# A change to a kernel

A Trainium2 kernel in raw Bass. Each change is traced through the code before it is run; then its result is given, and at the end why.

## The inputs

From the reference program:

~~~python
D_MODEL = 1024
BATCH = 1
SEQ = 512
DEPTH = 1
D_CONV = D_MODEL
CONV_K = 3
HEAD_DIM = 64
N_HEADS = D_MODEL // HEAD_DIM
N_KV_HEADS = 4
GROUP = N_HEADS // N_KV_HEADS
D_ATTN = N_HEADS * HEAD_DIM
D_KV = N_KV_HEADS * HEAD_DIM
WINDOW = 128
BLOCK = 128
ROPE_THETA = 10000.0
D_FF = 2816
N_MOD = 9
EPS = 1e-6
ADA_INIT = 0.5
NEG_INF = -1e30
IN_SPLITS = [D_CONV, D_CONV, D_CONV, D_ATTN, D_KV, D_KV, D_MODEL, D_MODEL]
IN_OFFSETS = [int(o) for o in np.cumsum(IN_SPLITS)[:-1]]
D_IN = int(sum(IN_SPLITS))
MEM_LEN = 256
MIX_WIDTH = D_MODEL
HGRN_WIDTH = MIX_WIDTH // 2
MLSTM_WIDTH = MIX_WIDTH - HGRN_WIDTH
HGRN_HEADS = 4
HGRN_HEAD_DIM = HGRN_WIDTH // HGRN_HEADS
MLSTM_HEADS = 4
MLSTM_HEAD_DIM = MLSTM_WIDTH // MLSTM_HEADS
CONV_WIDTH = 5
XATTN_HEADS = 4
XATTN_HEAD_DIM = D_MODEL // XATTN_HEADS
D_FF_2 = 4 * D_MODEL
CHUNK = 64
NORM_EPS = 1e-6
MLSTM_FGATE_BIAS = 3.0
D_IN_2 = 5 * HGRN_WIDTH + 4 * MLSTM_WIDTH + 4 * MLSTM_HEADS
_drawn_inputs = setup_inputs
def setup_inputs(seed=0):
    out = dict(first_inputs(seed))
    for name, value in second_inputs(seed + 1).items():
        if name != "x":
            out[name + "_2"] = value
    return out
def setup_inputs(seed=0):
    import zlib
    import numpy as np
    out = dict(_drawn_inputs(seed))
    spreads = {}
    factors = {'g_ffn1': 5.853,
     'sinks': 8.0,
     'g_ffn2': 6.203,
     'norm_xattn_2': 8.0,
     'norm_mem_2': 7.83,
     'hgrn_norm_2': 2.776,
     'mlstm_conv_b_2': 8.0,
     'mlstm_norm_2': 3.161,
     'norm_mlp_2': 6.451}
    for name, (base, spread) in spreads.items():
        noise = np.random.default_rng([zlib.crc32(name.encode()), seed]).standard_normal(out[name].shape)
        drawn = base * np.exp(spread * noise) if base else spread * noise
        out[name] = __import__('jax').numpy.asarray(drawn.astype(out[name].dtype))
    for name, factor in factors.items():
        out[name] = (out[name] * factor).astype(out[name].dtype)
    return out
~~~

## The kernel

This version passes the check below. Parts that the changes do not touch are left out, as marked.

~~~python
import math
from contextlib import ExitStack
import numpy as np
import concourse.bass as bass
from concourse import mybir
ALU = mybir.AluOpType
ACT = mybir.ActivationFunctionType
AX_X = mybir.AxisListType.X
F32 = mybir.dt.float32
F32R = mybir.dt.float32r
U8 = mybir.dt.uint8
P = 128
S = 512
D = 1024
DC = D // P
# ... lines 16 to 18 left out
N_ADA = N_MOD * DC
# ... lines 20 to 34 left out
V_FFN_LEN = 2 * (FF // P) + len(FF_PARTS) * DC
# ... lines 36 to 38 left out
V_MIX = V_FFN1 + V_FFN_LEN
# ... lines 40 to 42 left out
V_WO = V_AP + 16
V_FFN = (V_FFN1, V_WO + DC)
V_GATE = V_FFN[1] + V_FFN_LEN
# ... lines 46 to 54 left out
ADA_PART = (16, 36, 56, 72)
LATE_TILES = range(ADA_PART[3] - ADA_TAIL, N_ADA)
# ... lines 57 to 62 left out
def raw_of(v):
    if v < V_FFN1:
        return v
    if v >= V_MIX:
        return v + LATE_TILES[0] - ADA_HEAD_N
    part = (v - V_FFN1) // 24
    base, k, gu = V_FFN1 + PART_LEN * part, v - V_FFN1 - 24 * part, 2 * FF_PARTS[part]
    if part == 2 and k >= gu:
        return base + gu + k
    return base + 2 * k if k < gu + ADA_TAIL else base + gu + ADA_TAIL + k
def raw_of_ada(a):
    part = sum(a >= start for start in ADA_PART[1:])
    base, k, gu = V_FFN1 + PART_LEN * part, a - ADA_PART[part], 2 * FF_PARTS[part]
    return base + 2 * k + 1
def tail_tile(part, c, shift=0):
    k = c - shift
    return ADA_PART[part + 1] - ADA_TAIL + k if part < 2 and 0 <= k < ADA_TAIL else None
def step_of(a):
    return a - ADA_HEAD_N
def chunks_of(v):
    return FF_PARTS[2] if any(base + 60 <= v < base + V_FFN_LEN for base in V_FFN) else DC
# ... lines 84 to 86 left out
N_MEM, N_FFN1, N_MIX, N_FFN2, N_FINAL, N_XATTN, N_MLP, N_OUT, N_MIX2 = range(9)
GAIN = {N_FFN1: 0, N_MIX: 1, N_FFN2: 2, N_FINAL: 3, N_MIX2: 4, N_MEM: 5, N_XATTN: 6, N_MLP: 7, N_OUT: 8}
def columns(*names):
    at, where = 0, {}
    for name, n in names:
        where[name] = at
        at += n
    return where, at
VEC, N_VEC = columns(("c", DC), ("b_ada", N_ADA), ("gain", 9 * DC), ("conv_w", 3 * DC), ("b_in", 36), ("b_gate", 2),
                     ("lb", 8), ("hgrn_g", NH2), ("mconv_w", 5 * DC), ("mconv_b", DC), ("mlstm_g", NH2),
                     ("sinks", N_Q))
CON, N_CON = columns(("ident", P), ("ones", P), ("rot", P), ("tri", 2 * P), ("win", 2 * P), ("sel", 8 * P))
SUM, NEG_MAX, SINK, DEN, RDEN, ROW_MAX = range(6)
def build(nc, x_in, mem_in, vec_in, con_in, rope_in, mask_in, w8_in, w6_in, out):
# ... lines 101 to 106 stand in the diff
        raw = [sb(f"raw{i}", [P, DC * P]) for i in range(4)]
        whi = [sb(f"whi{i}", [P, DC * P], F32R) for i in range(2)]
        wlo = [sb(f"wlo{i}", [P, DC * P], F32R) for i in range(2)]
        xT = sb("xT", [P, DC, S])
# ... lines 111 to 119 left out
        mods = sb("mods", [P, N_ADA])
# ... lines 121 to 131 left out
        shift_col = sb("shift_col", [P, 2, 2])
        stat = sb("stat", [P, 2, 6, 4])
        acol = sb("acol", [P, 2, NB, 8])
        square = [sb(f"square{i}", [P, S]) for i in range(2)]
        square_sum = sb("square_sum", [P, S])
        rstd = sb("rstd", [P, S])
        normed = [sb(f"normed{i}", [P, S]) for i in range(2)]
# ... lines 139 to 145 stand in the diff
            n = int(np.prod(shape))
            assert at[0] + n <= WORK, (at, n)
            a = work[:, at[0]:at[0] + n]
            at[0] += n
            return a.rearrange("p (a b) -> p a b", b=shape[1]) if len(shape) == 2 else a
        qT = place(DC, S)
        kT = place(2, S)
        v_tok = place(NB, N_KV * HD)
# ... lines 154 to 159 stand in the diff
        probT = place(2, S)
        late_tile = [t.rearrange("p a b -> p (a b)") for t in (rope, kT, v_tok, probT)]
        rope_a, rope_b = prob[0], prob[1]
        mask_f32 = qT[:, 0:4, :].rearrange("p a b -> p (a b)")[:, 0:2 * LEVELS * P]
        mask_f32 = mask_f32.rearrange("p (a b) -> p a b", b=P)
        at[0] = 0
        hg = [{n: place(S) for n in ("q", "f0", "k0", "f1", "k1", "g", "v")} for _ in range(2)]
        q_fwd = place(S)
        fprod = [place(S) for _ in range(2)]
        scT = place(NB * (S + P))
        ml = [{"q": place(S + 4), "k": place(S + 4), "v": place(NB, P + 1), "o": place(S)} for _ in range(2)]
        gate_rows = place(S)
        floor_col = place(2 * NB * 8)
        den_col, den_max, square_col = place(2 * NB), place(2 * NB), place(NB)
        fsq_sum, fsq = q_fwd, fprod
        assert at[0] <= WORK
        at[0] = 0
        neg_m = place(2, S)
        ml_dm = place(2, S)
        ml_qk = [(place(S), place(S)), None]
        at[0] = 7 * S
        sT = [None, place(NB * (NB + 1) * P)]
        at[0] = 13 * S
        sT[0] = place(NB * (NB + 1) * P)
        tok = place(NB, P)
        at[0] += S
        ml_qk[1] = (place(S), place(S))
        assert at[0] <= 14 * S + 3 * S + NB * (S + P)
        rows_hbm = nc.dram_tensor("rows_hbm", (2, NB, S), F32)
        at[0] = 7 * S
        row = {n: place(S) for n in ("ig", "z", "t", "lf", "cum0", "cum1", "turn")}
        at[0] = 0
        at[0] = 2 * LEVELS * P
        mem_rstd = place(MEM)
        at[0] = 4 * S
# ... lines 195 to 199 left out
        at[0] = 25 * S
# ... lines 201 to 204 left out
        head_tile += [gated_in[:, i:i + D] for i in (0, 2 * S)]
        ident = con[:, CON["ident"]:CON["ident"] + P]
        ones = con[:, CON["ones"]:CON["ones"] + P]
# ... lines 208 to 212 left out
        def mod(kind, c):
            return mods[:, kind * DC + c:kind * DC + c + 1]
        SH = {N_FFN1: 0, N_MIX: 3, N_FFN2: 6}
        def shift(n, c):
            return mod(SH[n], c) if n in SH else zero_col[:, 0:1]
# ... lines 218 to 222 left out
        landed = [sem(f"landed{i}") for i in range(4)]
        w_hi = sem("w_hi")
        w_split = sem("w_split")
# ... lines 226 to 232 left out
        setup_v = sem("setup_v")
        setup_a = sem("setup_a")
        mods_done = sem("mods_done")
        sq_done, sq_added, sum_done = sem("sq_done"), sem("sq_added"), sem("sum_done")
# ... lines 237 to 243 stand in the diff
        vT_done, vtok_done = sem("vT_done"), sem("vtok_done")
        conv_step, pad_done = sem("conv_step"), sem("pad_done")
        score_done, masked, row_max, neg_max = sem("score_done"), sem("masked"), sem("row_max"), sem("neg_max")
        sink_sum, exp_done, den_done, rden_done = sem("sink_sum"), sem("exp_done"), sem("den_done"), sem("rden_done")
# ... lines 248 to 269 left out
        HALF = (slice(0, S // 2), slice(S // 2, S))
        half_bank = (bank[(V_END - 1) % 2], bank[V_END % 2])
        block = ctx.enter_context(nc.Block())
        def x_ready(eng, n, c):
# ... lines 274 to 277 left out
            v = {N_MIX: V_MIX - DC, N_FFN2: V_WO, N_FINAL: V_GATE - DC, N_XATTN: V_WO2, N_MLP: V_XO,
# ... lines 279 to 282 left out
        def width(n):
            return MEM if n == N_MEM else S
        NORMED_AT = {N_MEM: 0, N_FFN1: 0, N_MIX: 8, N_FFN2: 16, N_FINAL: 24, N_XATTN: 32, N_MLP: 32, N_OUT: 32}
        def gain_col(n, c):
# ... lines 287 to 292 stand in the diff
            hi, lo = swiglu_buffers(n != N_FFN1)[0]
            return hi[:, c, :], lo[:, c, :]
        def h_out(n, c):
            return (mem_hi[:, c, :], mem_lo[:, c, :]) if n == N_MEM else (hhi[:, c, :], hlo[:, c, :])
        def view(first, *dims):
            return bass.AP(first.tensor, first.offset, [first.ap[0], *dims])
        def early_late(early, late, blk, at_, n):
            return view(early[:, at_:at_ + 1], [2 * blk, n], [late.offset - early.offset + blk, 2], [1, blk])
# ... lines 301 to 337 left out
        def _(sp):
            sp.dma_start(vec[:], vec_in).then_inc(small_in, 16)
            def load(u, w, kc=DC):
                src = w8_in if kc == DC else w6_in
                sp.dma_start(raw[u % 4][:, 0:kc * P], src[w]).then_inc(landed[u % 4], 16)
            user = {raw_of(v): (w_split, v + 1) for v in range(V_END)}
            user |= {raw_of_ada(a): (ada_step, DC * (step_of(a) + 1)) for a in range(ADA_HEAD_N, LATE_TILES[0])}
            def load_at(u, w, kc=DC):
                if u >= 4:
                    sp.wait_ge(*user[u - 4])
                load(u, w, kc)
            row0 = raw_of(V_MIX) + len(LATE_TILES) - DC
            gate0 = row0 + V_GATE - V_MIX - DC
            kv0 = gate0 + V_XQ - V_GATE
            def load_tile(a):
                b = a - HEAD_SLOTS
                if 0 <= b:
                    sp.wait_ge(ada_done, b + 1)
                sp.dma_start(head_tile[a % HEAD_SLOTS], w8_in[a]).then_inc(tile_landed[a % HEAD_SLOTS], 16)
# ... lines 357 to 361 left out
            for part, kc in enumerate(FF_PARTS):
                v0, a0 = V_FFN1 + 24 * part, ADA_PART[part]
                u0 = raw_of(v0)
                for k in range(8):
                    load_at(u0 + k, u0 + k)
                with sp.Fori(1, kc // 2) as i:
                    for k in range(4):
                        sp.wait_ge(w_split, v0 + k - 1 + 4 * i)
                        load(u0 + 2 * k, u0 + 2 * k + 8 * i)
                        sp.wait_ge(ada_step, DC * (step_of(a0) + k - 1) + 4 * DC * i)
                        load(u0 + 2 * k + 1, u0 + 2 * k + 1 + 8 * i)
                for c in range(DC):
                    u = raw_of(v0 + 2 * kc + c)
# ... lines 375 to 385 stand in the diff
                            sp.wait_ge(w_split, v0 + k - 3 + 4 * i)
                            load(raw_of(v0 + k), w0 + k + 4 * i, kc)
# ... lines 388 to 395 stand in the diff
            sp.wait_ge(stored, 16 * DC)
        @block.gpsimd
        def _(pool):
            n_con = CON["sel"]
# ... lines 400 to 413 left out
            def spread(h):
                first = rows_hbm[0, h:h + 1, :]
                return bass.AP(first.tensor, first.offset, [[0, P], [NB * S, 2], [1, S]])
            def add_squares(n):
                w = width(n)
                for c in range(1, DC - 1):
# ... lines 420 to 422 left out
                    nc.gpsimd.tensor_tensor(square_sum[:, 0:w], square_sum[:, 0:w], square[c % 2][:, 0:w],
                                            ALU.add).then_inc(sq_added, 1)
                    if n == N_FINAL:
# ... lines 426 to 428 left out
                        nc.gpsimd.tensor_tensor(fsq_sum, fsq_sum, fsq[c % 2], ALU.add).then_inc(fsq_added, 1)
# ... lines 430 to 439 left out
            for n in range(N_MIX, N_OUT + 1):
                if n == N_MIX:
# ... lines 442 to 449 left out
                if n == N_FFN2:
                    pool.wait_ge(pv_done, 16)
                    first = raw_of(V_FFN1 + 48) + 4 * FF_PARTS[2]
# ... lines 453 to 461 left out
                if n == N_MIX:
                    for j in range(10):
                        turn_halves(j)
        @block.scalar
        def _(act):
            nxt = [0]
            def split(v, dv=0, u=None, du=0):
# ... lines 469 to 482 stand in the diff
                    nxt[0] = v + 2
            def norm_square(n, c):
                w = width(n)
                x_ready(act, n, c)
# ... lines 487 to 492 left out
            def stats(n):
# ... lines 494 to 497 left out
                nc.scalar.activation(root, src, ACT.Ln, bias=eps_col[:, 0:1], scale=1.0 / D).then_inc(rstd_ln, 1)
# ... lines 499 to 505 left out
            def shifted_hi(n, c):
                act.wait_ge(normed_done, NORMED_AT[n] + c + 1)
                nc.scalar.activation(shifted_out(n, c)[0], normed[c % 2][:], ACT.Identity,
                                     bias=shift(n, c)).then_inc(h_hi, 1)
            def early_operand_hi(n, c):
                x_ready(act, n, c)
                nc.scalar.activation(ghi[:, c, :], xT[:, c, :], ACT.Identity, bias=zero_col[:, 0:1],
                                     scale=gain_col(n, c)).then_inc(early_hi, 1)
            def early_norm(n, v, takes):
# ... lines 515 to 533 stand in the diff
                nc.scalar.activation(t, t, func, bias=shift_col[:, EARLY[n], v % 2:v % 2 + 1]).then_inc(evac[v % 2], 1)
            def operand_hi(j, c):
                nc.scalar.activation(ghi[:, c, :], opnd[j % 2][:], ACT.Copy).then_inc(op_hi, 1)
            def evacuate(v, out_ap, func, bias=None, scale=1.0, n=S):
                b = bank[v % 2][:, 0:n]
                if bias is None:
# ... lines 540 to 542 left out
            def swiglu(f):
                base, j0 = V_FFN[f], J_FFN[f]
                for part, kc in enumerate(FF_PARTS):
                    v0, j1 = base + 24 * part, j0 + 8 * part
                    op = swiglu_buffers(f)[1][0]
                    def body(i, last, early=False):
                        ru = 2 if f == 0 else 1
                        for k in range(2):
                            v = v0 + 2 * k
                            if early and k == 0:
                                act.wait_ge(evac[1], (v + 1) // 2 + 1)
                                nc.scalar.activation(op[:, 0:1, :], opnd[0][:].unsqueeze(1), ACT.Copy).then_inc(op_hi, 1)
                                continue
                            if not early:
                                split(v + 1, i, raw_of(v + 1), ru * i)
                            if v == V_FFN1 and isinstance(i, int) and i == 0:
# ... lines 559 to 561 left out
                            if k == 0:
                                split(v + 2, i, raw_of(v + 2), ru * i)
                            elif not last:
                                split(v0, i + 1, raw_of(v0), ru * (i + 1))
# ... lines 566 to 573 left out
                            nc.scalar.activation(op[:, g, :], opnd[k][:].unsqueeze(1), ACT.Copy).then_inc(op_hi, 1)
# ... lines 575 to 578 left out
                    for c in range(DC):
                        split(v0 + 2 * kc + c + 1)
                        if part == 2 and c > 0:
                            if f == 1:
                                scaled_hi(N_FINAL, c - 1)
                            else:
                                act.wait_ge(mods_done, 8)
# ... lines 586 to 593 left out
            act.wait_ge(mods_done, 1)
# ... lines 595 to 618 left out
            def turned_values(c):
                act.wait_ge(xvT_done, c + 1)
                nc.scalar.activation(xv[:, :, c * P:(c + 1) * P],
                                     bank[2 + c % 2][:, 0:MEM].rearrange("p (a b) -> p a b", b=P),
                                     ACT.Copy).then_inc(xv_done, 1)
# ... lines 624 to 692 left out
            for i in range(16):
                units = slot_units(i)
                lo = 0 if i % 4 else P
# ... lines 696 to 704 left out
            for c in range(DC):
# ... lines 706 to 708 left out
                nc.scalar.activation(ghi[:, c, :], qT[:, c, :], ACT.Copy).then_inc(op_hi, 1)
            for c in range(2 * DC):
                gate_unit(V_AP + c, V_AP)
            for c in range(DC):
# ... lines 713 to 715 left out
                nc.scalar.activation(hhi[:, c, :], merged[:, c, :], ACT.Copy).then_inc(op_hi, 1)
            for c in range(DC):
                split_next(V_WO + c)
                if c > 0:
                    act.wait_ge(mods_done, 11)
# ... lines 721 to 728 left out
            nc.scalar.activation(rstd[:], bank[4][:], ACT.Ln, bias=eps2_col[:, 0:1], scale=1.0 / D).then_inc(fr_ln, 1)
            act.wait_ge(sum_done, N_FINAL + 1)
            nc.scalar.activation(square_sum[:], bank[5][:], ACT.Ln, bias=eps_col[:, 0:1],
                                 scale=1.0 / D).then_inc(rstd_ln, 1)
# ... lines 733 to 751 left out
            def group_values(v):
                if V_HG <= v < V_ML and (v - V_HG) % 5 == 3:
                    h = (v - V_HG) // 5
                    act.wait_ge(vT_done, 2 + h + 1)
                    nc.scalar.activation(hg[h % 2]["v"], bank[5][:], ACT.Copy).then_inc(vtok_done, 1)
                elif v >= V_ML and (v - V_ML) % 4 == 2:
# ... lines 758 to 761 left out
                    nc.scalar.activation(ml[h % 2]["v"][:, :, 0:P], bank[4][:].rearrange("p (b f) -> p b f", f=P),
                                         ACT.Copy).then_inc(vtok_done, 1)
# ... lines 764 to 802 left out
            def decays(h, first=0, last=NB):
# ... lines 804 to 807 left out
                for b in range(first, last):
                    for dr in range(2):
# ... lines 810 to 813 left out
                        lo, hi = ((b + 1) * P, S) if dr == 0 else (0, b * P)
# ... lines 815 to 852 left out
            def head_hi(h):
                act.wait_ge(op_src, h + 1)
                nc.scalar.activation(ghi[:, h, :], opnd[h % 2][:], ACT.Copy).then_inc(op_hi, 1)
            def take_scores(h, z, dst):
# ... lines 857 to 860 left out
                nc.scalar.activation(dst, src, ACT.Copy).then_inc(sc_taken, 1)
            def mix_keys(h, z):
# ... lines 863 to 870 left out
                nc.scalar.activation(view(k_mix[:, 0:1], [2 * blk, n], [blk, 2], [1, blk]),
                                     early_late(s["k0"], s["k1"], blk, 0, n), ACT.Copy).then_inc(mixed, 1)
# ... lines 873 to 964 left out
            for c in range(DC + 4):
# ... lines 966 to 974 left out
                if c >= 5 and c % 2 == 1:
                    act.wait_ge(pv_out, 16 + (c - 5) // 2 + 1)
                    for e in range(2):
                        nc.scalar.activation(ghi[:, c - 5 + e, :], xq[:, c - 5 + e, :], ACT.Copy).then_inc(op_hi, 1)
# ... lines 979 to 985 left out
            def mlp(i, last):
                for c in range(DC):
# ... lines 988 to 995 left out
                    nc.scalar.activation(ghi[:, c, :], opnd[c % 2][:], ACT.Copy).then_inc(op_hi, 1)
                for c in range(DC):
                    v = V_MLP + DC + c
                    if c < DC - 1 or not last:
                        split(v + 1, 4 * i, raw_of(v + 1), 4 * i)
# ... lines 1001 to 1007 left out
            for hf, cols in enumerate(HALF):
# ... lines 1009 to 1011 left out
                nc.scalar.activation(rstd[:, cols], bank[4 + hf][:, cols], ACT.Ln, bias=eps_col[:, 0:1],
                                     scale=1.0 / D).then_inc(half_ln, 1)
# ... lines 1014 to 1020 left out
        def _(dve):
            nxt = [0]
            def split(v, dv=0):
                kc = chunks_of(v)
                u = raw_of(v)
                dve.wait_ge(w_hi, v + 1 + 4 * dv)
                if isinstance(dv, int) and v + 4 * dv == V_GATE:
                    for src, dst in GATE_COLS:
                        ins = nc.vector.tensor_tensor(gate_cols(wlo[v % 2], dst), gate_cols(raw[u % 4], src),
# ... lines 1030 to 1037 stand in the diff
                    nxt[0] = v + 2
            def stt(out_ap, in0, scalar, in1, op0, op1):
                return nc.vector.scalar_tensor_tensor(out=out_ap, in0=in0, scalar=scalar, in1=in1, op0=op0, op1=op1)
            def early_operand_lo(n, c):
                dve.wait_ge(early_hi, DC * EARLY[n] + c + 1)
# ... lines 1043 to 1074 stand in the diff
            def norm_scale(n, c):
                dve.wait_ge(h_ready, H_AT[n] + max(c - 1, 0))
                stt(normed[c % 2][:], xT[:, c, :], gain_col(n, c), rstd[:], ALU.mult, ALU.mult).then_inc(normed_done, 1)
            def shifted_lo(n, c):
                dve.wait_ge(h_hi, H_AT[n] + c + 1)
                hi, lo = shifted_out(n, c)
                stt(lo, normed[c % 2][:], shift(n, c), hi.bitcast(F32), ALU.add, ALU.subtract).then_inc(h_ready, 1)
            def scaled_lo(n, c):
                scale = fin_mix[:, 0, c:c + 1] if n == N_FINAL else gain_col(n, c)
                dve.wait_ge(h_hi, H_AT[N_MIX2 if n == N_FINAL else n] + c + 1)
                hi, lo = h_out(n, c)
                stt(lo, norm_src(n, c), scale, hi.bitcast(F32), ALU.mult, ALU.subtract).then_inc(h_ready, 1)
            def operand_lo(j, c, src=None, bufs=None):
                hi, lo = bufs or (ghi, glo)
                dve.wait_ge(op_hi, j + 1)
                nc.vector.tensor_tensor(lo[:, c, :], opnd[j % 2][:] if src is None else src,
                                        hi[:, c, :].bitcast(F32), ALU.subtract).then_inc(op_ready, 1)
            def residual(v, c, scale=None, dv=0):
                dve.wait_ge(unit_done, v + 1 + 4 * dv)
                if scale is None:
                    ins = nc.vector.tensor_tensor(xT[:, c, :], bank[v % 2][:], xT[:, c, :], ALU.add)
                else:
                    ins = stt(xT[:, c, :], bank[v % 2][:], scale, xT[:, c, :], ALU.mult, ALU.add)
                ins.then_inc(evac[v % 2], 1)
            def ada(a, da=0):
                u, acc = raw_of_ada(a), ada_acc[step_of(a) % 4]
                straight = isinstance(da, int)
                dve.wait_ge(landed[u % 4], 16 * (u // 4 + 1) + 8 * da)
# ... lines 1103 to 1112 left out
            def take_mods(a0, a1, upto=None):
                dve.wait_ge(ada_done, upto or a1)
                nc.vector.tensor_tensor(mods[:, a0:a1], bank[7][:, a0:a1], vec[:, VEC["b_ada"] + a0:VEC["b_ada"] + a1],
                                        ALU.add).then_inc(mods_done, 1)
            def mod_gain(n):
                k = SH[n] + 1
                g = slice(GAIN[n] * DC, (GAIN[n] + 1) * DC)
                stt(gscale[:, g], mods[:, k * DC:(k + 1) * DC], 1.0, gain[:, g], ALU.add, ALU.mult).then_inc(mods_done, 1)
            def swiglu(f):
                base, j0 = V_FFN[f], J_FFN[f]
                for part, kc in enumerate(FF_PARTS):
                    v0, j1 = base + 24 * part, j0 + 8 * part
                    op_hi_, op_lo_ = swiglu_buffers(f)[1]
                    def body(i, last, early=False):
                        for k in range(2):
                            v, j = v0 + 2 * k, j1 + k
                            if early and k == 0:
                                dve.wait_ge(op_hi, j + 1)
                                nc.vector.tensor_tensor(op_lo_[:, 0, :], opnd[0], op_hi_[:, 0, :].bitcast(F32),
                                                        ALU.subtract).then_inc(op_ready, 1)
# ... lines 1133 to 1141 left out
                            else:
                                split(v + 2 + 4 * i)
                            if f == 0:
                                ada(ADA_PART[part] + 2 * k + 1, 4 * i)
                            dve.wait_ge(evac[0], v // 2 + 1 + 2 * i)
                            dve.wait_ge(unit_done, v + 2 + 4 * i)
                            if j >= 2 or not isinstance(i, int) or i > 0:
# ... lines 1149 to 1151 left out
                            if isinstance(i, int):
# ... lines 1153 to 1155 left out
                            nc.vector.tensor_tensor(op_lo_[:, g, :], opnd[k][:].unsqueeze(1), op_hi_[:, g, :].bitcast(F32),
                                                    ALU.subtract).then_inc(op_ready, 1)
                    body(0, False, f == 1 and part == 0)
                    with dve.Fori(1, kc // 2 - 1) as i:
                        body(i, False)
                    body(kc // 2 - 1, True)
                    if f == 0 and part == 0:
                        take_mods(2 * DC, 3 * DC, ADA_PART[0] + 2 * kc)
                        dve.wait_ge(mods_done, 4)
                        nc.vector.tensor_scalar(mods[:, 2 * DC:3 * DC], mods[:, 2 * DC:3 * DC], 0.5, None,
                                                ALU.mult).then_inc(mods_done, 1)
                        dve.wait_ge(mods_done, 5)
                    v = v0 + 2 * kc
                    for c in range(DC):
                        split(v + c + 1)
                        if part == 2 and c > 0:
                            (scaled_lo if f == 1 else early_operand_lo)((N_MIX, N_FINAL)[f], c - 1)
# ... lines 1173 to 1178 stand in the diff
                                dve.wait_ge(fsq_added, c - 2)
                            stt(fsq_sum if c == 0 else fsq[c % 2], xT[:, c, :], fin_mix[:, 1, c:c + 1], xT[:, c, :],
                                ALU.mult, ALU.mult).then_inc(fsq_done, 1)
                        if f == 0 and tail_tile(part, c) is not None:
                            ada(tail_tile(part, c))
                    if f == 0:
                        take_mods(max(3 * DC, ADA_PART[part]), min(ADA_PART[part + 1], LATE_TILES[0]))
                    if f == 0 and part == 1:
                        dve.wait_ge(mods_done, 7)
                        mod_gain(N_MIX)
                nxt[0] = base + V_FFN_LEN + 1
# ... lines 1190 to 1193 left out
            nc.vector.tensor_tensor(lbt[:, 0, :], lbv, lbv, ALU.subtract).then_inc(setup_v, 1)
# ... lines 1195 to 1202 left out
            nc.vector.tensor_tensor(lbs[:, 0, :], lbt[:, 0, :], lbt[:, 0, :], ALU.subtract).then_inc(setup_v, 1)
            dve.wait_ge(setup_v, 5)
            nc.vector.tensor_scalar(lbs[:, 1, :], lbs[:, 0, :], -1.0, 1.0, ALU.mult, ALU.add).then_inc(setup_v, 1)
            gain = vec[:, VEC["gain"]:VEC["gain"] + 9 * DC]
            nc.vector.tensor_copy(gscale[:], gain).then_inc(mods_done, 1)
# ... lines 1208 to 1211 left out
            nc.vector.tensor_scalar(fin_mix[:, 1, :], fin_mix[:, 1, :], EPS, None, ALU.add).then_inc(setup_v, 1)
# ... lines 1213 to 1219 left out
            def tile_fold(a):
                w = head_tile[a % HEAD_SLOTS]
                for k in range(2):
# ... lines 1223 to 1227 left out
                    nc.vector.tensor_tensor(w[:, 0:n], w[:, 0:n], w[:, n:2 * n], ALU.add).then_inc(tile_step, 1)
# ... lines 1229 to 1259 left out
            for c in range(DC):
# ... lines 1261 to 1265 left out
                if c == 1:
                    take_mods(0, ADA_HEAD_N)
                    dve.wait_ge(mods_done, 2)
                    stt(gscale[:, 0:DC], mods[:, DC:2 * DC], 1.0, gain[:, 0:DC], ALU.add, ALU.mult).then_inc(mods_done, 1)
                    dve.wait_ge(mods_done, 3)
# ... lines 1271 to 1283 left out
            dve.wait_ge(mods_done, 9)
            mod_gain(N_FFN2)
            half = slice(8 * DC, LATE_TILES[0])
            nc.vector.tensor_scalar(mods[:, half], mods[:, half], 0.5, None, ALU.mult).then_inc(mods_done, 1)
            dve.wait_ge(mods_done, 11)
# ... lines 1289 to 1291 left out
            nc.vector.tensor_tensor(level_mask[:, 0:LEVELS, :], mask_f32[:, 0::2, :], mask_f32[:, 1::2, :], ALU.add).then_inc(pad_done, 1)
# ... lines 1293 to 1304 left out
            def rope_sum(j):
# ... lines 1306 to 1310 left out
                nc.vector.tensor_tensor(dst, rope_part(rope_a, j), rope_part(rope_b, j), ALU.add).then_inc(rope_done, 1)
# ... lines 1312 to 1327 left out
            def softmax_first(i, S_, lo, sink, scale):
# ... lines 1329 to 1334 left out
                for a in range(2):
                    src = bank[2 + a][:].rearrange("p (h k) -> p h k", k=2 * P)[:, :, lo:]
                    dst = S_[p][:, 2 * a:2 * a + 2, lo:]
                    if sink:
                        mask = win[:, lo:].unsqueeze(1).to_broadcast([P, 2, 2 * P - lo])
                        stt(dst, src, scale, mask, ALU.mult, ALU.add).then_inc(masked, 1)
# ... lines 1341 to 1343 left out
                nc.vector.tensor_reduce(stat[:, p, ROW_MAX, :], S_[p][:, :, lo:], AX_X, ALU.max).then_inc(row_max, 1)
                dve.wait_ge(row_max, i + 1)
                if sink:
# ... lines 1347 to 1351 left out
                    nc.vector.tensor_tensor(by_half[2], by_half[1], view(vcol("sinks", h0), [4, 2], [1, 2]),
                                            ALU.add).then_inc(sink_sum, 1)
# ... lines 1354 to 1356 left out
            def softmax_last(i, S_, lo, sink):
# ... lines 1358 to 1360 left out
                if sink:
                    nc.vector.tensor_tensor(stat[:, p, DEN, :], den, stat[:, p, SINK, :], ALU.add).then_inc(den_done, 1)
# ... lines 1363 to 1399 left out
            def gate_unit(v, base):
                c, k = divmod(v - base, 2)
                split_next(v)
                if k == 1:
# ... lines 1404 to 1408 left out
                    else:
# ... lines 1410 to 1412 left out
                        nc.vector.tensor_tensor(merged[:, c, :], merged[:, c, :], conv_out, ALU.add).then_inc(gated, 1)
            for i in range(16):
                units = slot_units(i)
                lo = 0 if i % 4 else P
# ... lines 1417 to 1433 left out
            def late_sum(k):
# ... lines 1435 to 1438 left out
                nc.vector.tensor_tensor(by_chunk, by_chunk, cact[:].unsqueeze(2).to_broadcast([P, DC, P]),
                                        ALU.mult).then_inc(late_step, 1)
                for fold in range(2):
                    n = D >> (fold + 1)
                    dve.wait_ge(late_step, 3 * k + fold + 1)
                    nc.vector.tensor_tensor(w[:, 0:n], w[:, 0:n], w[:, n:2 * n], ALU.add).then_inc(late_step, 1)
# ... lines 1445 to 1450 left out
            dve.wait_ge(mods_done, 12)
            nc.vector.tensor_scalar(mods[:, late], mods[:, late], 0.5, None, ALU.mult).then_inc(mods_done, 1)
# ... lines 1453 to 1455 left out
                    gate_unit(V_WO - 1, V_AP)
                operand_lo(J_M + c, c, src=merged[:, c, :], bufs=(hhi, hlo))
            for c in range(DC):
                split_next(V_WO + c)
# ... lines 1460 to 1465 stand in the diff
            swiglu(1)
            def unit_evac(v):
                dve.wait_ge(unit_done, v + 1)
                if v < V_ML and (v - V_HG) % 5 == 3 and v > V_HG + 5:
# ... lines 1470 to 1554 left out
            def head_start(h):
# ... lines 1556 to 1558 left out
                nc.vector.tensor_tensor(normed[1][:], s["k0"], s["k1"], ALU.add).then_inc(decay, 1)
# ... lines 1560 to 1568 left out
            nc.vector.tensor_scalar(acol[:], turned_rows(0), MLSTM_LOG_SCALE, None, ALU.add).then_inc(acol_done, 1)
# ... lines 1570 to 1584 left out
            def masked_rows(h):
# ... lines 1586 to 1588 left out
                for dr in range(2):
                    nc.vector.tensor_tensor(ml_dm[:, dr, :].rearrange("p (b t) -> p b t", t=P),
                                            neg_m[:, dr, :].rearrange("p (b t) -> p b t", t=P),
                                            tri[:, dr, :].unsqueeze(1).to_broadcast([P, NB, P]), ALU.add).then_inc(dm_done, 1)
# ... lines 1593 to 1618 left out
            def both(h):
                for j in range(NB):
                    dve.wait_ge(fwd_done, NB * h + j + 1)
                    stt(tok[:, j, :], token_out(1, j, P), den_col[:, NB + j:NB + j + 1], tok[:, j, :], ALU.mult,
                        ALU.add).then_inc(both_done, 1)
# ... lines 1624 to 1753 left out
            def mlp(i, last):
                for c in range(DC):
# ... lines 1756 to 1763 left out
                    nc.vector.tensor_tensor(glo[:, c, :], opnd[c % 2][:], ghi[:, c, :].bitcast(F32),
                                            ALU.subtract).then_inc(op_ready, 1)
# ... lines 1766 to 1774 left out
            for hf, cols in enumerate(HALF):
                x = xT[:, DC - 1, cols]
                dve.wait_ge(half_done, hf + 1)
                nc.vector.tensor_tensor(x, half_bank[hf][:, cols], x, ALU.add).then_inc(half_in, 1)
# ... lines 1779 to 1786 left out
        def _(pe):
            def unit(v, src, dv=0, n=S, first=None):
                kc = chunks_of(v)
                hi, lo = src
                pe.wait_ge(w_split, v + 1 + 4 * dv)
                if v >= 2 or not isinstance(dv, int):
                    pe.wait_ge(evac[v % 2], v // 2 + 2 * dv)
                wh, wl = whi[v % 2], wlo[v % 2]
                dst = bank[v % 2][:, 0:n]
                for c in range(kc):
                    if first is not None:
                        pe.wait_ge(first[0], first[1] + c + 1)
                    ws = slice(c * P, (c + 1) * P)
                    nc.tensor.matmul(dst, wh[:, ws], hi[:, c, :], start=c == 0, stop=False)
                    nc.tensor.matmul(dst, wh[:, ws], lo[:, c, :], start=False, stop=False)
                    ins = nc.tensor.matmul(dst, wl[:, ws], hi[:, c, :], start=False, stop=c == kc - 1)
                ins.then_inc(unit_done, 1)
            def unit_pair(v, src, first):
                hi, lo = src
                skew = 3
                for k in range(DC + skew):
                    for u, c in ((v, k), (v + 1, k - skew)):
                        if not 0 <= c < DC:
                            continue
                        if c == 0:
                            pe.wait_ge(w_split, u + 1)
                            pe.wait_ge(evac[u % 2], u // 2)
# ... lines 1814 to 1820 stand in the diff
                        if c == DC - 1:
                            ins.then_inc(unit_done, 1)
            def early_units(n, v):
# ... lines 1824 to 1837 stand in the diff
                hi, lo = src
                if c0 == 0:
                    pe.wait_ge(w_split, v + 1)
                    pe.wait_ge(evac[v % 2], v // 2)
                wh, wl, dst = whi[v % 2], wlo[v % 2], bank[v % 2][:, 0:n]
                for c in range(c0, c1):
                    if first is not None:
                        pe.wait_ge(first[0], first[1] + c + 1)
                    ws = slice(c * P, (c + 1) * P)
                    nc.tensor.matmul(dst, wh[:, ws], hi[:, c, :], start=c == 0, stop=False)
                    nc.tensor.matmul(dst, wh[:, ws], lo[:, c, :], start=False, stop=False)
                    ins = nc.tensor.matmul(dst, wl[:, ws], hi[:, c, :], start=False, stop=c == DC - 1)
# ... lines 1850 to 1852 left out
            def ada(a, da=0):
                pe.wait_ge(ada_step, DC * (step_of(a) + 1) + DC * da)
                acc = ada_acc[step_of(a) % 4]
                col = slice(a + da, a + da + 1) if isinstance(da, int) else bass.ds(a + da, 1)
                nc.tensor.matmul(bank[7][:, col], acc, ones[:, 0:1], start=True,
                                 stop=True).then_inc(ada_done, 1)
            def norm_sum(n):
                b = bank[5 if n == N_FINAL else 4][:, 0:width(n)]
                pe.wait_ge(sq_added, (DC - 2) * (n + 1))
                nc.tensor.matmul(b, ones, square_sum[:, 0:width(n)], start=True, stop=False)
                pe.wait_ge(sq_done, DC * (n + 1))
                nc.tensor.matmul(b, ones, square[1][:, 0:width(n)], start=False, stop=True).then_inc(sum_done, 1)
            def swiglu(f):
                base, j0 = V_FFN[f], J_FFN[f]
                n = (N_FFN1, N_FFN2)[f]
                H, G = swiglu_buffers(f)
                for part, kc in enumerate(FF_PARTS):
                    v0, j1, a0 = base + 24 * part, j0 + 8 * part, ADA_PART[part]
                    def body(i, first=None):
# ... lines 1872 to 1875 left out
                        for k in range(4 if together else 0, 4):
# ... lines 1877 to 1879 left out
                            if f == 0 and k == 2 and isinstance(i, int):
                                pe.wait_ge(mods_done, (2, 6, 7)[part])
# ... lines 1882 to 1900 left out
            def tile_sum(a):
# ... lines 1902 to 1904 left out
                nc.tensor.matmul(bank[7][:, a:a + 1], w[:, P:2 * P], ones[:, 0:1], start=False, stop=True).then_inc(ada_done, 1)
# ... lines 1906 to 1955 left out
            def scores(i):
                g, n = divmod(i, 4)
                lo = 0 if n else P
# ... lines 1959 to 2017 left out
            for c in range(1, 2 * DC):
                unit(V_AP + c, H if c % 2 == 0 else G, first=(op_ready, J_O) if c == 1 else None)
                if c % 2 == 1 and 5 <= c < 13:
# ... lines 2021 to 2024 left out
                    nc.tensor.matmul(col, late_tile[k][:, P:2 * P], ones[:, 0:1], start=False, stop=True).then_inc(ada_done, 1)
# ... lines 2026 to 2028 left out
            pe.wait_ge(w_split, V_GATE + 1)
            pe.wait_ge(evac[V_GATE % 2], V_GATE // 2)
            wh, wl, dst = whi[V_GATE % 2], wlo[V_GATE % 2], bank[V_GATE % 2][0:40, :]
# ... lines 2032 to 2041 left out
            nc.tensor.matmul(bank[4][:], ones, fsq[1], start=False, stop=True).then_inc(fsum_done, 1)
# ... lines 2043 to 2123 left out
            def head_sum(h):
# ... lines 2125 to 2127 left out
                nc.tensor.matmul(bank[4][:], ones, square[0][:], start=True, stop=True).then_inc(hsum_done, 1)
# ... lines 2129 to 2308 left out
            def half_part(hf, c0, c1):
                v = V_END - 1
                wh, wl, dst = whi[v % 2], wlo[v % 2], half_bank[hf][:, HALF[hf]]
# ... lines 2312 to 2318 left out
            def half_sums(hf):
# ... lines 2320 to 2323 left out
                nc.tensor.matmul(dst, ones, square[1][:, HALF[hf]], start=False, stop=True).then_inc(half_sum, 1)
            pe.wait_ge(w_split, V_END)
# ... lines 2326 to 2338 left out
    for half in (0, HD):
# ... lines 2340 to 2367 left out
def pack(a):
    heads = np.array([[4 * (2 * m + half) + j for half in range(2)] for m in range(2) for j in range(4)]).ravel()
    order = (heads[:, None] * HD + np.arange(HD)).ravel()
    def swiglu(w_gu, w_down):
        gu = in_turn(tiles(w_gu[:, :FF]), tiles(w_gu[:, FF:]))
        out, at = [], 0
        for kc in FF_PARTS:
# ... lines 2375 to 2379 left out
    for part, (gu, down) in enumerate(swiglu(a["w1_gu"][0], a["w1_down"][0])):
# ... lines 2381 to 2403 left out
    for part in range(MLP_PARTS):
# ... lines 2405 to 2435 left out
~~~

## The check

Each version is built for the chip and then run in the instruction-level simulator with its race detector on. The run must end, and the outputs must be finite and agree with the reference within bounds. A version can fail by a data race, a semaphore race, a deadlock, NaN or inf, wrong values, a read of memory that it has not written, or a refusal by the build. The simulator fills memory that was never written with NaN and refuses most reads of bytes that still belong to an earlier tile.

## Change 1, to the kernel above

~~~diff
--- before.py
+++ after.py
@@ -101,6 +101,8 @@
     with ExitStack() as ctx:
         def sb(name, shape, dt=F32):
             return ctx.enter_context(nc.sbuf_tensor(name, shape, dt))
+        def next_at():
+            return -(-nc.sbuf_base // 32) * 32
         def sem(name):
             return ctx.enter_context(nc.semaphore(name))
         bank = [ctx.enter_context(nc.psum_tensor(f"bank{i}", [P, S], F32)) for i in range(8)]
@@ -139,7 +141,9 @@
         gated_in = sb("gated_in", [P, 4 * S])
         gate_in = [gated_in[:, i * S:(i + 1) * S] for i in range(2)]
         opnd = [gated_in[:, (2 + i) * S:(3 + i) * S] for i in range(2)]
+        shift_tile = [gated_in[:, 2 * i * S:2 * (i + 1) * S] for i in range(2)]
         WORK = 16100
+        work_at = next_at()
         work = sb("work", [P, WORK])
         at = [0]
         def place(*shape):
@@ -154,6 +158,9 @@
         rope = place(2, S)
         conv_in = [place(S + 2) for _ in range(2)]
         conv_out = place(S)
+        place(-(at[0] % -8))
+        ahead = [nc.alloc_sbuf_tensor_at(f"ahead{i}", [P, DC * P], F32R, offset=work_at + 4 * (at[0] + i * DC * P))
+                 for i in range(4)]
         merged = place(DC, S)
         ada_acc = [merged[:, 0, i * P:(i + 1) * P] for i in range(4)]
         prob = [place(4, 2 * P) for _ in range(2)]
@@ -237,7 +244,7 @@
         rstd_ln, rstd_done = sem("rstd_ln"), sem("rstd_done")
         normed_done, h_hi, h_ready = sem("normed_done"), sem("h_hi"), sem("h_ready")
         early_hi, early_ready, early_scaled = sem("early_hi"), sem("early_ready"), sem("early_scaled")
-        shift_done, shift_in = sem("shift_done"), sem("shift_in")
+        shift_done, shift_in, shift_step = sem("shift_done"), sem("shift_in"), sem("shift_step")
         op_src, op_hi, op_ready = sem("op_src"), sem("op_hi"), sem("op_ready")
         rope_signed, rope_cos, rope_sin, rope_done = sem("rope_signed"), sem("rope_cos"), sem("rope_sin"), sem("rope_done")
         rot_landed = [sem(f"rot_landed{i}") for i in range(2)]
@@ -287,6 +294,9 @@
             return gscale[:, GAIN[n] * DC + c:GAIN[n] * DC + c + 1]
         H_AT = {N_MEM: 0, N_FFN1: 8, N_MIX: 16, N_FFN2: 24, N_MIX2: 32, N_XATTN: 40, N_MLP: 48}
         EARLY = {N_MIX: 0, N_FFN2: 1}
+        AHEAD = (V_MIX + 2, V_MIX + 3, V_FFN[1] + 2, V_FFN[1] + 3)
+        def split_buffers(v):
+            return (ahead[2 * (v % 2)], ahead[2 * (v % 2) + 1]) if v in AHEAD else (whi[v % 2], wlo[v % 2])
         def swiglu_buffers(f):
             return ((hhi, hlo), (ghi, glo)) if f else ((ghi, glo), (hhi, hlo))
         def shifted_out(n, c):
@@ -375,11 +385,9 @@
                     load_at(u, u if kc == DC else c, kc)
                     if tail_tile(part, c) is not None:
                         load_at(u + 1, u + 1)
-            def run(v0, v1, w0, kc=DC, shifts=None):
+            def run(v0, v1, w0, kc=DC):
                 for k in range(4):
                     load_at(raw_of(v0 + k), w0 + k, kc)
-                if shifts is not None:
-                    sp.wait_ge(shift_done, shifts)
                 if v1 - v0 >= 8:
                     with sp.Fori(1, (v1 - v0) // 4) as i:
                         for k in range(4):
@@ -388,8 +396,8 @@
                 for k in range((v1 - v0) // 4 * 4, v1 - v0):
                     load_at(raw_of(v0 + k), w0 + k, kc)
             down2 = V_FFN[1] + 60
-            run(V_MIX, V_FFN[1], row0, shifts=2)
-            run(V_FFN[1], down2, row0 + V_FFN[1] - V_MIX, shifts=4)
+            run(V_MIX, V_FFN[1], row0)
+            run(V_FFN[1], down2, row0 + V_FFN[1] - V_MIX)
             run(down2, V_GATE, DC, FF_PARTS[2])
             run(V_GATE, V_XQ, gate0)
             run(V_XQ, V_END, kv0 + 2 * DC)
@@ -469,14 +477,15 @@
                 kc = chunks_of(v)
                 u = raw_of(v) if u is None else u
                 act.wait_ge(landed[u % 4], 16 * (u // 4 + 1) + 16 * du)
-                if v >= 2 or not isinstance(dv, int):
+                if not isinstance(dv, int) or v >= 2 and v + 4 * dv not in AHEAD:
                     act.wait_ge(unit_done, v - 1 + 4 * dv)
                 if isinstance(dv, int) and v + 4 * dv == V_GATE:
                     for src, dst in GATE_COLS:
                         ins = nc.scalar.activation(gate_cols(whi[v % 2], dst), gate_cols(raw[u % 4], src), ACT.Copy)
                     ins.then_inc(w_hi, 1)
                     return
-                nc.scalar.activation(whi[v % 2][:, 0:kc * P], raw[u % 4][:, 0:kc * P], ACT.Copy).then_inc(w_hi, 1)
+                hi = split_buffers(v + 4 * dv)[0] if isinstance(dv, int) else whi[v % 2]
+                nc.scalar.activation(hi[:, 0:kc * P], raw[u % 4][:, 0:kc * P], ACT.Copy).then_inc(w_hi, 1)
             def split_next(v):
                 if nxt[0] <= v + 1 < V_END:
                     split(v + 1)
@@ -515,19 +524,18 @@
                 norm_square(n, DC - 1)
                 early_operand_hi(n, DC - 1)
                 split(v + 1)
+                split(v + 2)
+                split(v + 3)
+                nxt[0] = v + 4
                 stats(n)
-                shifted_hi(n, 0)
-                shifted_hi(n, 1)
+                for c in range(3):
+                    shifted_hi(n, c)
                 early_take(n, v, *takes[0])
-                split(v + 2)
-                for c in range(2, 5):
+                for c in range(3, 7):
                     shifted_hi(n, c)
                 if takes[1] is not None:
                     early_take(n, v + 1, *takes[1])
-                split(v + 3)
-                nxt[0] = v + 4
-                for c in range(5, DC):
-                    shifted_hi(n, c)
+                shifted_hi(n, DC - 1)
             def early_take(n, v, t, func):
                 act.wait_ge(shift_in, EARLY[n] + 1)
                 act.wait_ge(early_scaled, 2 * EARLY[n] + v % 2 + 1)
@@ -1030,8 +1038,9 @@
                                                       gate_cols(whi[v % 2], dst).bitcast(F32), ALU.subtract)
                     ins.then_inc(w_split, 1)
                     return
-                nc.vector.tensor_tensor(wlo[v % 2][:, 0:kc * P], raw[u % 4][:, 0:kc * P],
-                                        whi[v % 2][:, 0:kc * P].bitcast(F32), ALU.subtract).then_inc(w_split, 1)
+                hi, lo = split_buffers(v + 4 * dv) if isinstance(dv, int) else (whi[v % 2], wlo[v % 2])
+                nc.vector.tensor_tensor(lo[:, 0:kc * P], raw[u % 4][:, 0:kc * P], hi[:, 0:kc * P].bitcast(F32),
+                                        ALU.subtract).then_inc(w_split, 1)
             def split_next(v):
                 if nxt[0] <= v + 1 < V_END:
                     split(v + 1)
@@ -1043,32 +1052,41 @@
                 stt(glo[:, c, :], xT[:, c, :], gain_col(n, c), ghi[:, c, :].bitcast(F32), ALU.mult,
                     ALU.subtract).then_inc(early_ready, 1)
             def early_norm(n, v, takes):
+                split(v + 2)
+                split(v + 3)
+                nxt[0] = v + 4
+                dve.wait_ge(shift_done, EARLY[n] + 1)
+                nc.vector.tensor_copy(shift_col[:, EARLY[n], :], bank[6][:, 0:2]).then_inc(shift_in, 1)
                 dve.wait_ge(rstd_done, n + 1)
                 norm_scale(n, 0)
                 norm_scale(n, 1)
                 shifted_lo(n, 0)
-                dve.wait_ge(shift_done, 2 * EARLY[n] + 2)
-                nc.vector.tensor_copy(shift_col[:, EARLY[n], :], bank[6][:, 0:2]).then_inc(shift_in, 1)
-                early_take(n, v, takes[0])
                 norm_scale(n, 2)
                 shifted_lo(n, 1)
-                split(v + 2)
-                norm_scale(n, 3)
-                shifted_lo(n, 2)
-                norm_scale(n, 4)
+                early_take(n, v, takes[0])
+                for c in range(3, 7):
+                    norm_scale(n, c)
+                    shifted_lo(n, c - 1)
                 early_take(n, v + 1, takes[1])
-                shifted_lo(n, 3)
+                norm_scale(n, 7)
+                shifted_lo(n, 6)
                 if n == N_FFN2:
                     dve.wait_ge(evac[v % 2], v // 2 + 1)
                     dve.wait_ge(early_scaled, 2 * EARLY[n] + 2)
                     stt(opnd[0], opnd[0], shift_col[:, EARLY[n], 1:2], gate_in[0], ALU.add,
                         ALU.mult).then_inc(evac[(v + 1) % 2], 1)
-                split(v + 3)
-                nxt[0] = v + 4
-                for c in range(5, DC):
-                    norm_scale(n, c)
-                    shifted_lo(n, c - 1)
                 shifted_lo(n, DC - 1)
+            def shift_fold(n, k):
+                e, u, w = EARLY[n], raw_of((V_MIX, V_FFN[1])[EARLY[n]] + k), shift_tile[k]
+                step = 4 * (2 * e + k)
+                dve.wait_ge(landed[u % 4], 16 * (u // 4 + 1))
+                s = mods[:, SH[n] * DC:(SH[n] + 1) * DC].unsqueeze(2).to_broadcast([P, DC, P])
+                nc.vector.tensor_tensor(w.rearrange("p (a b) -> p a b", b=P), raw[u % 4][:].rearrange("p (a b) -> p a b", b=P),
+                                        s, ALU.mult).then_inc(shift_step, 1)
+                for fold in range(3):
+                    half = D >> (fold + 1)
+                    dve.wait_ge(shift_step, step + fold + 1)
+                    nc.vector.tensor_tensor(w[:, 0:half], w[:, 0:half], w[:, half:2 * half], ALU.add).then_inc(shift_step, 1)
             def early_take(n, v, t):
                 dve.wait_ge(unit_done, v + 1)
                 nc.vector.tensor_tensor(t, bank[v % 2][:], rstd[:], ALU.mult).then_inc(early_scaled, 1)
@@ -1173,6 +1191,8 @@
                         if f == 1 and part == 0 and c == 0:
                             dve.wait_ge(mods_done, 13)
                         residual(v + c, c, mod(2 if f == 0 else 8, c))
+                        if f == 0 and part == 2 and c in (DC - 3, DC - 2):
+                            shift_fold(N_MIX, c - DC + 3)
                         if f == 1 and part == 2:
                             dve.wait_ge(evac[(v + c) % 2], (v + c) // 2 + 1)
                             if c > 2:
@@ -1460,6 +1480,8 @@
                 if c > 0:
                     early_operand_lo(N_FFN2, c - 1)
                 residual(V_WO + c, c, mod(5, c))
+                if c in (DC - 3, DC - 2):
+                    shift_fold(N_FFN2, c - DC + 3)
             early_operand_lo(N_FFN2, DC - 1)
             split(V_FFN[1] + 1)
             early_norm(N_FFN2, V_FFN[1], (gate_in[0], opnd[0]))
@@ -1814,7 +1836,7 @@
                         if u == v:
                             pe.wait_ge(first[0], first[1] + c + 1)
                         ws = slice(c * P, (c + 1) * P)
-                        wh, wl, dst = whi[u % 2], wlo[u % 2], bank[u % 2]
+                        (wh, wl), dst = split_buffers(u), bank[u % 2]
                         nc.tensor.matmul(dst[:], wh[:, ws], hi[:, c, :], start=c == 0, stop=False)
                         nc.tensor.matmul(dst[:], wh[:, ws], lo[:, c, :], start=False, stop=False)
                         ins = nc.tensor.matmul(dst[:], wl[:, ws], hi[:, c, :], start=False, stop=c == DC - 1)
@@ -1824,14 +1846,10 @@
                 A, first = (ghi, glo), (early_ready, DC * EARLY[n])
                 unit_part(v, A, 0, 3, first=first)
                 norm_sum(n)
-                pe.wait_ge(mods_done, (8, 11)[EARLY[n]])
+                pe.wait_ge(shift_step, 8 * (EARLY[n] + 1))
                 for k in range(2):
-                    u = raw_of(v + k)
-                    pe.wait_ge(landed[u % 4], 16 * (u // 4 + 1))
-                    for c in range(DC):
-                        ins = nc.tensor.matmul(bank[6][:, k:k + 1], raw[u % 4][:, c * P:(c + 1) * P], shift(n, c),
-                                               start=c == 0, stop=c == DC - 1)
-                    ins.then_inc(shift_done, 1)
+                    ins = nc.tensor.matmul(bank[6][:, k:k + 1], shift_tile[k][:, 0:P], ones[:, 0:1], start=True, stop=True)
+                ins.then_inc(shift_done, 1)
                 unit_part(v, A, 3, DC, first=first)
                 unit(v + 1, A)
             def unit_part(v, src, c0, c1, first=None, n=S):
~~~

### Trace

1. Hunks in order.
- `next_at()` rounds `nc.sbuf_base` up to 32.
- `shift_tile` makes two 1024-column views of `gated_in`; `work_at` is taken before `work`.
- A pad is placed before `merged`, and four F32R tensors `ahead` are put at fixed offsets.
- New semaphore `shift_step`; new `AHEAD` and `split_buffers`.
- SP loses both `shift_done` waits.
- ACT `split` skips `unit_done` for `AHEAD` and writes `ahead`; ACT `early_norm` is reordered.
- DVE `split` writes `ahead`; its `early_norm` is reordered; `shift_fold` is new and is called twice per early norm.
- PE `unit_pair` reads `split_buffers`; `early_units` replaces 16 matmuls into `bank[6]` with two.

2. Where does `ahead` lie? The hunk shows lines 154-159 whole. Before the pad, `at` is 4096+1024+1024+1024+1028+512 = 8708. `8708 % -8` is -4, so `place(4)` gives 8712, and 4*8712 = 34848 = 32*1089. Each `ahead[i]` is 1024 words, so the four span 8712 to 12808, exactly `merged` (8*512 = 4096). After it come `prob` to 14856 and `probT` to 15880, under 16100. Whether the allocator rounds as `next_at` does is builder behaviour not printed; 32-byte rounding is consistent, and a mismatch would shift the alias by a few bytes.

3. Who else uses those bytes at `V_MIX+2`? `ada_acc` is `merged[:, 0, ...]`, inside `ahead[0]`. ACT writes it with no `unit_done` wait of its own. However, `split(v + 1)` precedes it on ACT, and for `V_MIX+1` it runs `act.wait_ge(unit_done, v - 1 + 4 * dv)`, that is `V_MIX`: the last down unit is finished. In part 2 no `ada` call is among the down units, since `tail_tile` returns None for part 2. The TensorE page says matmuls complete in program order, so a PE read of `ada_acc` issued before that unit is finished. The exact PE line is left out (1882 to 1900).

4. Who uses them at `V_FFN[1]+2`? `merged` is read by ACT into `hhi` and by DVE `operand_lo(J_M + c, c, src=merged...)` into `hlo`. Again `split(V_FFN[1]+1)` waits for unit `V_WO+7`, whose operands need those reads. DVE writes `ahead[1]` and `ahead[3]` after `w_hi`, so behind ACT. The overlays placed from `at[0] = 0` that reach past 8712, such as `scT` (8704 to 11264), belong to the heads stage after `swiglu(1)`. `fsq_sum` and `fsq` span 7168 to 8704 and stay below. No conflict is visible.

5. Do writers and readers of weights agree on buffers? For v = `V_MIX+2`, ACT, DVE and `unit_pair` all call `split_buffers`. `unit`, `unit_part` and the Fori bodies use `whi`/`wlo`. Early units are v and v+1 only, outside `AHEAD`. The calls of `unit_pair` for v+2 are left out; `range(4 if together else 0, 4)` shows that a separate path does the first four. With symbolic `dv` the buffers stay `whi`. In `swiglu(1)` the early body makes only `split(v0, i + 1, ...)`, that is `V_FFN[1]+4`, which waits `unit_done >= V_FFN[1]+3` before overwriting `whi`; its last reader there was the early unit. That holds.

6. Can SP overwrite `raw` under `shift_fold`, now that its waits are gone? The old reader was PE; the new one is DVE. Slot `raw_of(V_MIX)` is reloaded after `w_split >= V_MIX+1`. In part 2, `split(v + c + 1)` at c = 7 is `split(V_MIX)`, while the folds run at c = 5 and c = 6. Before `V_FFN[1]` they run at `V_WO+5` and `V_WO+6`, also ahead of that split. The last fold instruction follows the raw read on the same queue, and each fold waits on `shift_step`, so the raw read is complete before `w_split` rises.

7. Do the tiles land in time, or does DVE block itself? The load for `V_MIX` waits for the split of `V_MIX-4`, and that for `V_MIX+1` for the split of `V_MIX-3`. At c = 5 DVE has already split `V_MIX-2`; at c = 6, `V_MIX-1`. The numbering fits: from the constants part 2 ends at raw index `V_FFN1+119` and `V_MIX` is `V_FFN1+120`. For `V_FFN[1]` the load needs `w_split >= V_WO+5`, and at c = 5 `split_next` has passed `V_WO+6`. No cycle.

8. Is the fold right? `w[p, c, m] = raw[p, c, m] * mods[p, 3*DC + c]`, then halves 512, 256, 128 are added, so columns 0:128 hold the sum over c. The matmul with `ones[:, 0:1]` sums over partitions, giving the former product. The counts: `step` = 0, 4, 8, 12, four increments each; waits `step+1..3`; PE waits 8 and 16. The zero-stride broadcast on DVE matches `late_sum`. All operands are in SBUF and start at partition 0.

9. Are `mods` ready without the removed PE wait? Columns 24:32 come from the part-0 `take_mods` (24 to 36), the sixth `mods_done`; columns 48:56 from 36 to 56, the seventh. DVE runs `dve.wait_ge(mods_done, 7)` in part 1, before either fold. The halving covers columns from 64 on, so it leaves them alone.

10. Is `gated_in` free for `shift_tile`? At c = 5 of part 2 the last `opnd` reader on ACT has raised `op_hi`, which DVE awaited before `op_lo`. DVE itself consumed `gate_in` in the multiply that raises `evac[1]`, and ACT waited for that before raising `op_hi`. Before `V_FFN[1]` the last gate unit precedes on DVE, and there DVE waits for the `evac` of its own multiply that reads `gate_in`. Afterwards `early_take` writes `gate_in[0]` and `opnd[0]`, behind `dve.wait_ge(shift_done, EARLY[n] + 1)`; the increment is on the second matmul, so both PE reads are over. The counts 1 and 2 match.

11. Does `bank[6]` behave? Each column is one start-and-stop matmul, so the second clearing of written bits costs nothing. The DVE copy waits `shift_done`. No other engine is printed on that bank here.

12. Do the reordered early norms deadlock? DVE's splits v+2 and v+3 need only ACT's, which come before `stats`. `shift_done` needs `norm_sum`, which needs ACT and Pool, not later DVE work. DVE then runs scale 0, scale 1, lo 0, scale 2, lo 1, take 0. ACT runs hi 0, 1, 2, then take 0: hi 2 needs scale 2, already issued. Middle trip c = 4: lo 3 needs hi 3, behind ACT's take 0, whose `early_scaled` and `shift_in` are raised. Through c = 6, lo 5 needs hi 5. DVE take 1 waits for unit v+1, which needs only early operands. Scale 7 waits `h_ready` +6, met by lo 0 to lo 5. Then lo 6, and lo 7 behind ACT hi 7. For `N_FFN2` the `stt` waits `evac[v % 2]`, raised by ACT's take 0 after `shift_in`, so its `shift_col` scalar is fresh. `normed` reuse is guarded by `h_ready`. It runs through.

13. Weighing. No fault stands. The riskiest new access is the ACT write into `ahead[0]` over `ada_acc` and `merged` without its own `unit_done` wait; `split(v + 1)` just before closes it with its wait for the preceding unit. What remains is the unseen allocator calls and the hidden `unit_pair` calls. The version is expected to pass.

Verdict before the run: it passes the check (chance of passing: 83 in 100).

### Result

The version passed the check. It also gave the right result on a Trainium2 chip.

## Why change 1 passed

A near version was refused by the build:

~~~text
AssertionError: SBUF tensor ahead0_49 offset=198064 not aligned to 32
  line 2450, in kernel: build(nc, *args)
  line 161, in build: ahead = [nc.alloc_sbuf_tensor_at(f"ahead{i}", [P, DC * P], F32R, offset=work_at + 4 * (at[0] + i * DC * P))
~~~

From that version to this one:

~~~diff
--- before.py
+++ after.py
@@ -159,4 +159,5 @@
         conv_in = [place(S + 2) for _ in range(2)]
         conv_out = place(S)
+        place(-(at[0] % -8))
         ahead = [nc.alloc_sbuf_tensor_at(f"ahead{i}", [P, DC * P], F32R, offset=work_at + 4 * (at[0] + i * DC * P))
                  for i in range(4)]
@@ -484,5 +485,5 @@
                     ins.then_inc(w_hi, 1)
                     return
-                hi = split_buffers(v)[0] if isinstance(dv, int) else whi[v % 2]
+                hi = split_buffers(v + 4 * dv)[0] if isinstance(dv, int) else whi[v % 2]
                 nc.scalar.activation(hi[:, 0:kc * P], raw[u % 4][:, 0:kc * P], ACT.Copy).then_inc(w_hi, 1)
             def split_next(v):
@@ -1038,5 +1039,5 @@
                     ins.then_inc(w_split, 1)
                     return
-                hi, lo = split_buffers(v) if isinstance(dv, int) else (whi[v % 2], wlo[v % 2])
+                hi, lo = split_buffers(v + 4 * dv) if isinstance(dv, int) else (whi[v % 2], wlo[v % 2])
                 nc.vector.tensor_tensor(lo[:, 0:kc * P], raw[u % 4][:, 0:kc * P], hi[:, 0:kc * P].bitcast(F32),
                                         ALU.subtract).then_inc(w_split, 1)
~~~

The easiest place to break was the hand-placed overlay `ahead`, and the line that keeps it right is `place(-(at[0] % -8))`. Before it, `at[0]` is 4096+1024+1024+1024+1028+512 = 8708 words; the pad makes it 8712, where `merged` then starts.

The near version lacked the pad. Its message, `SBUF tensor ahead0_49 offset=198064 not aligned to 32`, gives `work_at` = 198064 − 4·8708 = 163232, a multiple of 32, whereas 198064 leaves 16. With the pad the offset is 198080 = 32·6190, and each later tensor adds 4096 bytes. The 32-byte rule comes from the message.

The near version also had `split_buffers(v)[0]`. ACT's last trip in `body(kc // 2 - 1, True)` calls `split(v + 1, i, ...)` and `split(v + 2, i, ...)` with an integer `i`. For `V_FFN[1]` in part 0 the unshifted names are `V_FFN[1] + 3` and `V_FFN[1] + 2`, both in `AHEAD`, so the high halves would go to `ahead` while PE `unit` reads `whi`. `split_buffers(v + 4 * dv)` prevents that. That failure was not run, since the build stopped first.

The missing `unit_done` wait on `AHEAD` writes is covered by ACT's preceding `split(v + 1)`, which waits for unit `v - 1`.

The trace in hindsight. The forecast was right. Step 2 decided it: 8708, the pad to 8712 and the multiple of 32 all recount, and steps 3 and 4 closed the reuse of `merged`. 

Step 5 left a gap: it covered symbolic `dv` but not the last trip's integer `dv`, which `v + 4 * dv` keeps right.

Step 2's doubt about rounding is not settled by the near message: `next_at` itself rounds up to 32, so a `work_at` that is a multiple of 32 does not show where the allocator puts `work`. That the first tensor lies on `merged` is consistent with the pass. Step 4 did not cover the left-out overlays at `4 * S` and `25 * S`. Steps 3, 5 and 11 rested partly on left-out lines.

To carry over. When a tensor is placed by hand inside another, add up its byte offset against the builder's alignment. When a unit number selects a buffer in a function that also takes a trip count, check the last unrolled trip, where the bare number and the real unit differ.
